# A change to a kernel

A Trainium2 kernel in Tile. Each change is traced through the code before it is run; then its result is given, and at the end why.

## The inputs

From the reference program:

~~~python
D_MODEL = 2048
BATCH = 1
SEQ = 256
DEPTH = 1
DIFF_HEADS = 8
DIFF_D = 64
NSA_HEADS = 8
NSA_KV = 2
NSA_GROUP = NSA_HEADS // NSA_KV
NSA_DK = 128
NSA_DV = 128
CMP_LEN = 32
CMP_STRIDE = 16
CMP_HIDDEN = 256
SLC_LEN = 64
SLC_TOPK = 16
WINDOW = 512
N_BUCKETS = 32
MAX_DISTANCE = 128
D_FF = 5632
CONV_W = 3
Q_BLOCK = 128
EPS = 1e-6
NEG = -1e30
FORCE = 1e30
TINY = 1e-30
DIFF_QK = DIFF_HEADS * 2 * DIFF_D
DIFF_V = DIFF_HEADS * 2 * DIFF_D
NSA_Q = NSA_HEADS * NSA_DK
NSA_K = NSA_KV * NSA_DK
NSA_V = NSA_KV * NSA_DV
N_GATES = NSA_HEADS * 3
SPLIT_SIZES = (DIFF_QK, DIFF_QK, DIFF_V, NSA_Q, NSA_K, NSA_V, NSA_K, NSA_V, NSA_K, NSA_V, N_GATES)
IN_COLS = 2 * DIFF_QK + DIFF_V + NSA_Q + 3 * (NSA_K + NSA_V) + N_GATES
MIX_WIDTH = DIFF_HEADS * 2 * DIFF_D + NSA_HEADS * NSA_DV
N_MIXERS = 2
N_A_LAYERS = (DEPTH + N_MIXERS - 1) // N_MIXERS
N_B_LAYERS = DEPTH // N_MIXERS
HGRN_EXPAND = 128
HGRN_HEADS = D_MODEL // HGRN_EXPAND
HGRN_KEY_DIM = HGRN_HEADS * HGRN_EXPAND
def setup_inputs(seed=0):
    out = dict(first_inputs(seed))
    for name, value in second_inputs(seed + 1).items():
        if name != "x":
            out[name + "_2"] = value
    return out
def setup_inputs(seed=0):
    import zlib
    import numpy as np
    out = dict(_drawn_inputs(seed))
    spreads = {}
    factors = {'lambda_q2': 51.384,
     'cmp_pos_k': 8.0,
     'conv_b': 5.499,
     'hgrn_gnorm_2': 16.437,
     'norm_pre_mix_2': 3.585,
     'norm_post_mix_2': 4.931,
     'norm_pre_ffn_2': 4.331,
     'norm_post_ffn_2': 23.139}
    for name, (base, spread) in spreads.items():
        noise = np.random.default_rng([zlib.crc32(name.encode()), seed]).standard_normal(out[name].shape)
        drawn = base * np.exp(spread * noise) if base else spread * noise
        out[name] = __import__('jax').numpy.asarray(drawn.astype(out[name].dtype))
    for name, factor in factors.items():
        out[name] = (out[name] * factor).astype(out[name].dtype)
    return out
~~~

## The kernel

This version passes the check below. Parts that the changes do not touch are left out, as marked.

~~~python
import math
from collections import deque
from contextlib import ExitStack
import numpy as np
import concourse.bass as bass
import concourse.tile as tile
from concourse import mybir
from concourse._compat import with_exitstack
F32 = mybir.dt.float32
F32R = mybir.dt.float32r
I32 = mybir.dt.int32
AF = mybir.ActivationFunctionType
ALU = mybir.AluOpType
AX = mybir.AxisListType
P = 128
T = 256
D = 2048
KB = D // P
DFF = 5632
FB = DFF // P
EPS = 1e-6
NEG = -1e30
TINY = 1e-30
LAM_INIT = 0.8 - 0.6 * math.exp(-0.3 * 0)
NCMP = 15
WAVE = 8
CH = 512
UNIT = 1024
VW = [408, 384, 384, 384]
LEVELS = [1, 2, 4, 8, 16, 32, 64]
LOAD_AHEAD = 4
SPLIT_AHEAD = 2
TICK = 4
STAG = 1
def view(t, off, dims):
    a = t if isinstance(t, bass.AP) else t[:]
    return bass.AP(tensor=a.tensor, offset=a.offset + off, ap=[list(a.ap[0])] + [list(d) for d in dims])
class Background:
    def __init__(self):
        self.tasks = deque()
        self.count = 0
    def add(self, gen):
        self.tasks.append(gen)
    def step(self):
        for _ in range(len(self.tasks)):
            g = self.tasks.popleft()
            try:
                next(g)
                self.tasks.append(g)
            except StopIteration:
                pass
    def tick(self):
        self.count += 1
        if self.count % TICK == 0:
            self.step()
    def flush(self):
        while self.tasks:
            self.step()
class Permits:
    def __init__(self, n):
        self.free = n
    def enter(self, n=1):
        while self.free < n:
            yield
        self.free -= n
    def leave(self, n=1):
        self.free += n
class Operand:
    def __init__(self, hi, lo, ready=False):
        self.hi, self.lo = hi, lo
        self.ready = set(range(FB)) if ready else set()
class Weights:
    def __init__(self, nc, units, ws, wh, wl):
        self.nc, self.units = nc, units
        self.ws, self.wh, self.wl = ws, wh, wl
        self.cur = self.loaded = self.done = 0
        self.raw, self.halves = {}, {}
    def load(self, i):
        ap, nkb, ncols = self.units[i]
        t = self.ws.tile([P, UNIT], F32, name="ws")[:, :nkb * ncols]
        for c in self.pieces(i):
            self.nc.sync.dma_start(t[:, c], ap[:, c])
        self.raw[i] = t
    def pieces(self, i):
        n = self.units[i][1] * self.units[i][2]
        m = n if i else n // 2
        return [slice(c, c + m) for c in range(0, n, m)]
    def split(self, i):
        _, nkb, ncols = self.units[i]
        n = nkb * ncols
        h = self.wh.tile([P, UNIT], F32R, name="wh")[:, :n]
        l = self.wl.tile([P, UNIT], F32R, name="wl")[:, :n]
        src = self.raw.pop(i)
        for c in self.pieces(i):
            self.nc.scalar.activation(h[:, c], src[:, c], AF.Copy)
            self.nc.vector.tensor_tensor(l[:, c], src[:, c], h[:, c], op=ALU.subtract)
        self.halves[i] = [t.rearrange("p (k c) -> p k c", k=nkb) for t in (h, l)]
    def ahead(self, i):
        while self.loaded < min(len(self.units), i + 1 + LOAD_AHEAD):
            self.load(self.loaded)
            self.loaded += 1
            if self.done < self.loaded - LOAD_AHEAD + SPLIT_AHEAD:
                self.split(self.done)
                self.done += 1
        while self.done < min(len(self.units), i + 1 + SPLIT_AHEAD):
            self.split(self.done)
            self.done += 1
    def take(self):
        i = self.cur
        self.cur += 1
        self.ahead(i)
        return self.halves.pop(i)
@with_exitstack
def two_blocks(ctx: ExitStack, tc: tile.TileContext, a: dict, out: bass.AP, dbg=None):
    nc = tc.nc
    bg = Background()
    const = ctx.enter_context(tc.tile_pool(name="const", bufs=1))
    small = ctx.enter_context(tc.tile_pool(name="small", bufs=4))
    ws_p = ctx.enter_context(tc.tile_pool(name="ws", bufs=5))
    wh_p = ctx.enter_context(tc.tile_pool(name="wh", bufs=3))
    wl_p = ctx.enter_context(tc.tile_pool(name="wl", bufs=3))
    fr_p = ctx.enter_context(tc.tile_pool(name="fr", bufs=2))
    act_p = ctx.enter_context(tc.tile_pool(name="acts", bufs=1))
    ps_mm = ctx.enter_context(tc.tile_pool(name="ps_mm", bufs=4, space=bass.MemoryType.PSUM))
    ps_bg = ctx.enter_context(tc.tile_pool(name="ps_bg", bufs=4, space=bass.MemoryType.PSUM))
    dram = ctx.enter_context(tc.tile_pool(name="dram", bufs=1, space=bass.MemoryType.DRAM))
# ... lines 127 to 129 left out
    banks = Permits(4)
    lend = [0, False]
    def mm_ps(*cuts):
        if not mm_free.free and lend[0] and banks.free:
            t, owner = bg_ps(), banks
        else:
            while not mm_free.free:
                assert bg.tasks
                bg.step()
            t, owner = ps_mm.tile([P, 512], F32, name="mm"), mm_free
        owner.free -= 1
        if owner is banks:
            lend[0] -= 1
        views = [t[:, a:b] for a, b in cuts]
        left = [len(cuts), owner]
        for v in views:
            mm_use[id(v)] = (v, left)
        return views
    def evacuated(v):
        left = mm_use.pop(id(v))[1]
        left[0] -= 1
        if not left[0]:
            left[1].free += 1
            if left[1] is banks and lend[1]:
                lend[0] += 1
    def bg_ps():
        return ps_bg.tile([P, 512], F32, name="bg")
    units = []
    planned = {}
    def plan(name, count, n, ncols):
        at = planned.get(name, 0)
        planned[name] = at + count
        units.extend((a[name][u], n, ncols) for u in range(at, at + count))
    def plan_f(name):
        plan(name, 2, 8, P)
    def plan_v(name, width, nkb=KB):
        plan(name, nkb // 2, 2, width)
    HSEQ = []
    for h in range(KB):
        if h % 4 == 0:
            HSEQ.append(("v", h // 4))
        HSEQ += [(h, 0), (h, 1), (h, 2)]
        if h < KB - 4:
            HSEQ.append((h, 3))
    HSEQ += [(h, 3) for h in range(KB - 4, KB)]
    HSEQ = HSEQ[1:9] + HSEQ[:1] + HSEQ[9:]
    plan("win_w", KB, WAVE, P)
    plan_v("win_va", VW[0])
    plan("cw1", 16, 4, 2 * P)
    for i in range(8):
        if i in (1, 4, 5):
            plan_v("win_vb", VW[1])
        for j in range(3):
            plan_f("win_f")
    for mix_out, ffn, then in (("wout", "wup", "wdown"), ("hout", "f2in", "f2out")):
        if mix_out == "hout":
            plan("hin_w", KB, WAVE, P)
            for h, j in HSEQ[WAVE:]:
                if h == "v":
                    plan_v("hv", CH)
                else:
                    plan_f("hin")
        plan(mix_out + "_w", KB, 2, CH)
        for c in range(2):
            plan_v(mix_out, CH)
        plan(ffn + "_w", KB, WAVE, P)
        for i in range(2 * FB - WAVE):
            plan_f(ffn)
        for c in range(4):
            plan_v(then, CH, FB)
    W = Weights(nc, units, ws_p, wh_p, wl_p)
    def later(fn, *args, lag=1):
        def gen():
            for _ in range(lag):
                yield
            fn(*args)
        bg.add(gen())
    x = act_p.tile([P, 2, D], F32, name="x")
    def slot(s, name, shape=(P, KB, T), dtype=F32R):
        return act_p.tile(list(shape), dtype, name=name, tag=s)
    ident = const.tile([P, P], F32, name="ident")
    gains = const.tile([P, 4, KB], F32, name="gains")
    half = const.tile([P, 2], F32, name="half")
    nc.vector.memset(half, -0.5)
    ones = const.tile([P, P], F32, name="ones")
    nc.vector.memset(ones, 1.0)
    warm = const.tile([P, 2], F32, name="warm")
    nc.scalar.activation(warm, half, AF.Copy)
    xv = a["x"].rearrange("(t p) d -> p t d", t=2)
    first = ExitStack()
    ac = first.enter_context(tc.tile_pool(name="ac", bufs=1))
    xT = ac.tile([P, KB, T], F32, name="xT", tag="ml")
    nc.sync.dma_start(xT[:, 0:1, :], a["xT"][:, 0:1, :])
    nc.scalar.dma_start(gains, a["gains"])
    W.load(0)
    W.loaded = 1
    for k, n in ((1, 1), (2, 2), (4, 4), (8, 8)):
        nc.scalar.dma_start(xT[:, k:k + n, :], a["xT"][:, k:k + n, :])
    later(nc.sync.dma_start, ident, a["ident"], lag=8)
    def load_const(name, shape, dtype=F32, lag=0):
        t = const.tile(shape, dtype, name="c_" + name)
        if lag:
            later(nc.sync.dma_start, t, a[name], lag=lag)
        else:
            nc.gpsimd.dma_start(t, a[name])
        return t
    convw = load_const("convw", [P, 2 * FB, 3], lag=60)
    convb = load_const("convb", [P, 2 * FB], lag=60)
    f2conv = load_const("f2conv", [P, 2 * FB, 3], lag=60)
    lbr = load_const("lbr", [P, 2, KB], lag=17)
    lb = const.tile([P, 2, KB], F32, name="lb")
    lb1 = const.tile([P, 2, KB], F32, name="lb1")
    def lower_bounds():
        e = small.tile([P, 2, KB], F32, name="lbe", bufs=1)
        nc.vector.tensor_tensor(e, lbr, lbr, op=ALU.subtract)
        nc.scalar.activation(e, e, AF.Exp)
        s = small.tile([P, 2, KB], F32, name="lbs", bufs=1)
        nc.vector.reciprocal(s, e)
        nc.vector.tensor_mul(s, s, e)
        nc.vector.tensor_tensor(lb, s, s, op=ALU.subtract)
        nc.vector.tensor_scalar(lb1, lb, -1.0, 1.0, op0=ALU.mult, op1=ALU.add)
    G_PRE1, G_PREF1, G_PRE2, G_PREF2 = range(4)
    def need(src, k):
        while k not in src.ready:
            assert bg.tasks
            bg.step()
    def block(src):
        ps, = mm_ps((0, T))
        for k0 in range(0, KB, 8):
            h, l = W.take()
            for j in range(8):
                k = k0 + j
                need(src, k)
                nc.tensor.matmul(ps, h[:, j, :], src.hi[:, k, :], start=k == 0, stop=False)
                nc.tensor.matmul(ps, h[:, j, :], src.lo[:, k, :], start=False, stop=False)
                if j % 3 < 2:
                    bg.tick()
            for j in range(8):
                k = k0 + j
                nc.tensor.matmul(ps, l[:, j, :], src.hi[:, k, :], start=False, stop=k == KB - 1)
                if j % 4 == 3:
                    bg.tick()
        return ps
    def wave(src, before=None, after=None):
        pss = []
        for k in range(KB):
            if before:
                before(k)
            h, l = W.take()
            need(src, k)
            sh, sl = src.hi[:, k, :], src.lo[:, k, :]
            for b in range(WAVE):
                first = k == 0 and b % 2 == 0
                if first:
                    pss += mm_ps((0, T), (T, 2 * T))
                nc.tensor.matmul(pss[b], h[:, b, :], sh, start=first, stop=False, skip_group_check=True)
                nc.tensor.matmul(pss[b], h[:, b, :], sl, start=False, stop=False, skip_group_check=True)
                if b % 4 != 3:
                    bg.tick()
                if after and b in (0, 3):
                    after(k, b)
            for b in range(WAVE):
                nc.tensor.matmul(pss[b], l[:, b, :], sh, start=False, stop=k == KB - 1, skip_group_check=True)
                if b % 4 == 3:
                    bg.tick()
        lend[0] = 2
        return pss
    def rows_of(src, k, t, half):
        return (src.lo if half else src.hi)[:, k, t * P:(t + 1) * P]
    def v_unit(pss, src, k0, h, l, n, last):
        for j in range(n):
            need(src, k0 + j)
            for t, ps in enumerate(pss):
                nc.tensor.matmul(ps, rows_of(src, k0 + j, t, 0), h[:, j, :], start=k0 + j == 0, stop=False)
                nc.tensor.matmul(ps, rows_of(src, k0 + j, t, 1), h[:, j, :], start=False, stop=False)
                bg.tick()
        if n > 1:
            bg.tick()
        for j in range(n):
            for t, ps in enumerate(pss):
                nc.tensor.matmul(ps, rows_of(src, k0 + j, t, 0), l[:, j, :], start=False, stop=k0 + j == last)
            bg.tick()
        if n > 1:
            bg.tick()
    def v_chunk(src, width, nkb=KB):
        pss = [mm_ps((0, width))[0] for _ in range(2)]
        for k in range(0, nkb, 2):
            v_unit(pss, src, k, *W.take(), 2, nkb - 1)
        return pss
    def wave_t(src):
        pss = [[mm_ps((0, CH))[0] for _ in range(2)] for _ in range(2)]
        for k in range(KB):
            h, l = W.take()
            for c in range(2):
                v_unit(pss[c], src, k, h[:, c:c + 1, :], l[:, c:c + 1, :], 1, KB - 1)
        lend[0] = 2
        return pss
    def rsqrt_of(ps2, scale, name):
        ms = small.tile([P, 2], F32, name=name + "_ms")
        nc.vector.tensor_scalar(ms, ps2, scale, EPS, op0=ALU.mult, op1=ALU.add)
        r = small.tile([P, 2], F32, name=name + "_r")
        nc.gpsimd.tensor_tensor(r, ms, half, op=ALU.pow)
        return r
    def diagonals(r):
        dg = small.tile([P, 2, P], F32, name="dg", bufs=2)
        nc.vector.tensor_scalar(dg[:, 0, :], ident, r[:, 0:1], None, op0=ALU.mult)
        nc.scalar.activation(dg[:, 1, :], ident, AF.Copy, scale=r[:, 1:2])
        return dg
    def spread(dg):
        ps = bg_ps()[:, :T]
        nc.tensor.matmul(ps, ones, dg.rearrange("p a b -> p (a b)"), start=True, stop=True)
        return ps
    def total(ss, name):
        s2 = small.tile([P, 2], F32, name=name)
        nc.vector.tensor_reduce(s2, ss, axis=AX.X, op=ALU.add)
        return s2
    def head_norm(po, pool):
        ss = small.tile([P, 2], F32, name="hss")
        on = pool.tile([P, 2, P], F32, name="on")
        for t in range(2):
            nc.scalar.activation(on[:, t, :], po[:, t * P:(t + 1) * P], AF.Square, accum_out=ss[:, t:t + 1])
        yield
        rs = rsqrt_of(ss, 1.0 / P, "head")
        yield
        for t in range(2):
# ... lines 355 to 362 left out
        yield
        return pt
    class Front:
        def __init__(self, g, h, xT=None):
            self.g, self.h, self.xT = g, h, xT
            self.ss = small.tile([P, 2, 4], F32, name="fss")
            self.R = self.r = None
        def make(self, k):
            if self.xT is not None:
                ps = self.xT[:, k, :]
            else:
                ps = bg_ps()[:, :T]
                for t in range(2):
                    nc.tensor.transpose(ps[:, t * P:(t + 1) * P], x[:, t, k * P:(k + 1) * P], ident)
            gk = gains[:, self.g, k:k + 1]
            nc.scalar.activation(self.h.hi[:, k, :], ps, AF.Copy, scale=gk)
            nc.vector.scalar_tensor_tensor(self.h.lo[:, k, :], ps, gk, self.h.hi[:, k, :],
                                           op0=ALU.mult, op1=ALU.subtract)
            self.h.ready.add(k)
        def squares(self, c):
            for t in range(2):
                sq = small.tile([P, CH], F32, name="sq", bufs=2)
                nc.scalar.activation(sq, x[:, t, c * CH:(c + 1) * CH], AF.Square, accum_out=self.ss[:, t, c:c + 1])
        def factor(self):
            self.r = rsqrt_of(total(self.ss, "fs"), 1.0 / D, "front")
            self.dg = diagonals(self.r)
        def finish(self):
            self.R = fr_p.tile([P, T], F32, name="R")
            nc.scalar.activation(self.R, spread(self.dg), AF.Copy)
    class Back:
        def __init__(self, name, yg):
            self.yg = yg
            self.gb = slot("B", "gb", (P, D), F32)
            g = a[name]
            nc.gpsimd.dma_start(self.gb, bass.AP(tensor=g.tensor, offset=g.offset, ap=[[0, P], [1, D]]))
            self.ss = small.tile([P, 2, 4], F32, name="bss")
        def square(self, c, t, ps):
            sq = small.tile([P, CH], F32, name="sq", bufs=2)
            nc.scalar.activation(sq, ps, AF.Square, accum_out=self.ss[:, t, c:c + 1])
        def gain(self, c, t, ps):
            cols = slice(c * CH, (c + 1) * CH)
            nc.vector.tensor_mul(self.yg[:, t, cols], ps, self.gb[:, cols])
            evacuated(ps)
        def evac(self, c, pss):
            for t, ps in enumerate(pss):
                self.square(c, t, ps)
                self.gain(c, t, ps)
        def factor(self, pss):
            self.evac(3, pss)
            self.r = rsqrt_of(total(self.ss, "bs"), 1.0 / D, "back")
        def residual(self, o, n):
            for t in range(2):
                xs = x[:, t, o:o + n]
                nc.vector.scalar_tensor_tensor(xs, self.yg[:, t, o:o + n], self.r[:, t:t + 1], xs,
                                               op0=ALU.mult, op1=ALU.add)
    def boundary(back, pss, g, h, xT=None):
        fr = Front(g, h, xT)
        if back:
            back.factor(pss)
            back.residual(0, P)
            fr.make(0)
            back.residual(P, P)
        else:
            fr.make(0)
        def before(k):
            if back and k % 2 == 0 and k < KB - 2:
                back.residual((k + 2) * P, 2 * P)
            if not back and k in (2, 5, 8, 10):
                c = slice((k // 3 if k < 10 else 3) * CH, (k // 3 if k < 10 else 3) * CH + CH)
                nc.scalar.dma_start(x[:, :, c], xv[:, :, c])
        def after(k, b):
            if b == 0:
                if k == 0:
                    fr.make(1)
                return
            if k < KB - 2:
                fr.make(k + 2)
            c = ({4: 0, 7: 1, 10: 2, 13: 3} if back else {6: 0, 9: 1, 12: 2, 14: 3}).get(k)
            if c is not None:
                fr.squares(c)
            if k == KB - 2:
                fr.factor()
            if k == KB - 1:
                fr.finish()
        return fr, wave(h, before, after)
    def out_chunks(src, name, pool, tag):
        pss = wave_t(src)
        back = Back(name, pool.tile([P, 2, D], F32, name="yg", tag=tag))
        for c in range(2):
            later(back.evac, c, pss[c])
        later(back.evac, 2, v_chunk(src, CH))
        pss = v_chunk(src, CH)
        bg.flush()
        return back, pss
    with first:
        hhl = Operand(slot("A", "hh"), slot("B", "hl"))
        mhl = Operand(ac.tile([P, KB, T], F32R, name="mh"), None)
        V = ac.tile([P, 2, sum(VW)], F32, name="V")
        kT = ac.tile([P, 2, 2, T], F32, name="kT")
        pos = ac.tile([P, 2, 32], F32, name="pos")
        later(nc.sync.dma_start, pos, a["pos"], lag=12)
        subln = ac.tile([P, 1], F32, name="subln")
        later(nc.sync.dma_start, subln, a["subln"], lag=13)
        lq = ac.tile([64, 4], F32, name="lq")
        later(nc.sync.dma_start, lq, a["lq"], lag=14)
        cmask = ac.tile([P, 2, 2, NCMP], F32, name="cmask")
        later(nc.sync.dma_start, cmask, a["cmask"], lag=15)
        cw2 = ac.tile([P, 2, 2, P], F32, name="cw2")
        later(nc.sync.dma_start, cw2, a["cw2"], lag=16)
        kcc = ac.tile([P, 2 * NCMP], F32, name="kcc")
        vcc = ac.tile([NCMP, 2, P], F32, name="vcc")
        gate = ac.tile([P, 2, 24], F32, name="gate")
        lam = ac.tile([P, 1], F32, name="lam")
        g08 = ac.tile([P, 1], F32, name="g08")
        bias = ac.tile([P, 16, T], F32, name="bias", tag="bias")
        pcs = [ac.tile([P, 2, P], F32, name=f"pcs{i}") for i in range(2)]
# ... lines 479 to 481 left out
        cm = cp.enter_context(tc.tile_pool(name="cm", bufs=1))
        kcs = cm.tile([P, 2, 2, T], F32, name="kcs")
        bh = [cm.tile([P, 32, 2 * NCMP], F32R, name=f"bh{i}") for i in range(2)]
        bl = [cm.tile([P, 32, 2 * NCMP], F32R, name=f"bl{i}") for i in range(2)]
        relx = cm.tile([33, 16], F32, name="relx")
        nc.vector.memset(relx[32:33, :], NEG)
        later(nc.sync.dma_start, relx[0:32, :], a["relb"], lag=10)
        onehot = cm.tile([33, 384], F32, name="onehot")
        later(nc.sync.dma_start, onehot, a["onehot"], lag=11)
        def setup_small():
            for _ in range(20):
                yield
            ps = bg_ps()
            nc.tensor.matmul(ps[:16, :384], relx, onehot, start=True, stop=True)
            row = cm.tile([16, 384], F32, name="row")
            nc.vector.tensor_copy(row, ps[:16, :384])
            scr = dram.tile([16, P, 384], F32, name="scr")
            yield
            yield
            nc.scalar.dma_start(scr, row[:, None, :].to_broadcast([16, P, 384]))
            for _ in range(20):
                yield
# ... lines 504 to 506 left out
            prod = small.tile([64, 2], F32, name="lprod")
            nc.vector.tensor_mul(prod, lq[:, 0:2], lq[:, 2:4])
            yield
            yield
            ps2 = bg_ps()
            nc.tensor.matmul(ps2[:, 0:2], ones[:64, :], prod, start=True, stop=True)
            e = small.tile([P, 2], F32, name="lexp")
            nc.scalar.activation(e, ps2[:, 0:2], AF.Exp)
            nc.vector.tensor_tensor(lam, e[:, 0:1], e[:, 1:2], op=ALU.subtract)
            nc.vector.tensor_scalar(lam, lam, LAM_INIT, None, op0=ALU.add)
            nc.vector.tensor_scalar(g08, subln, 1.0 - LAM_INIT, None, op0=ALU.mult)
            lower_bounds()
        bg.add(setup_small())
        fr, pss = boundary(None, None, G_PRE1, hhl, xT)
        def evac(dst, ps, scale=1.0):
            nc.vector.scalar_tensor_tensor(dst, ps, scale, fr.R, op0=ALU.mult, op1=ALU.mult)
            evacuated(ps)
        def evac_cmp(i, g, ps):
            evac(kcs[:, i, g, :], ps)
        def gather_blocks(i):
            yield
            yield
            for g in range(2):
                b = cm.tile([P, 32, NCMP], F32, name="blk")
# ... lines 531 to 546 left out
        def gather_all():
            for i in range(2):
                yield from gather_blocks(i)
        bg.add(gather_all())
        have_v = set()
        def evac_v(pss, c):
            o = sum(VW[:c])
            for t in range(2):
                nc.scalar.activation(V[:, t, o:o + VW[c]], pss[t], AF.Copy, scale=fr.r[:, t:t + 1])
                evacuated(pss[t])
            if c == 0:
                nc.scalar.activation(gate, V[:, :, 0:24], AF.Exp, scale=-1.0)
                nc.vector.tensor_scalar(gate, gate, 1.0, None, op0=ALU.add)
                nc.vector.reciprocal(gate, gate)
            have_v.add(c)
        later(evac_v, v_chunk(hhl, VW[0]), 0)
        lend[0] = 0
        mhl.lo = ac.tile([P, KB, T], F32R, name="ml", tag="ml")
# ... lines 565 to 579 left out
        at = hp.enter_context(tc.tile_pool(name="at", bufs=2))
        q3 = hp.enter_context(tc.tile_pool(name="q3", bufs=3))
        state = set()
        def finish_cmp():
            yield
            hg = at.tile([2 * NCMP, 2, T], F32, name="hg", bufs=1)
# ... lines 586 to 594 left out
            hT = at.tile([P, 2, 2, n], F32, name="hT", bufs=1)
# ... lines 596 to 614 left out
        VS = {0: 24, 1: 24 + 256 + 512}
        VD = [24 + 256 + P * i for i in range(4)] + [24 + 256 + 512 + 256 + P * i for i in range(4)]
        def softmax_stats(n):
            return (small.tile([P, n], F32, name="mx"), small.tile([P, n], F32, name="ng"),
                    small.tile([P, n], F32, name="sm"), small.tile([P, n], F32, name="rc"))
        def score_max(dst, ps, b, mx):
            nc.vector.tensor_tensor_reduce(dst, ps, b, scale=1.0, scalar=NEG * 2, op0=ALU.add,
                                           op1=ALU.max, accum_out=mx)
        def inverse(rc, sm):
            nc.vector.tensor_scalar(rc, sm, TINY, None, op0=ALU.max)
            nc.vector.reciprocal(rc, rc)
        def split_out(kb, src, gain=1.0):
            hi, lo = mhl.hi[:, kb, :], mhl.lo[:, kb, :]
            nc.scalar.activation(hi, src, AF.Copy, scale=gain)
            yield
            nc.vector.scalar_tensor_tensor(lo, src, gain, hi, op0=ALU.mult, op1=ALU.subtract)
            mhl.ready.add(kb)
        heads = Permits(4)
        def nsa_head(i, q):
# ... lines 634 to 649 left out
            s_ = at.tile([P, 2, 384], F32, name="s_", bufs=3)
            c_ = at.tile([P, 2, NCMP], F32, name="ncs")
# ... lines 652 to 672 left out
            rg = small.tile([P, 3, 2], F32, name="rg")
# ... lines 674 to 686 left out
            for s in range(2):
# ... lines 688 to 692 left out
                d = at.tile([P, 512], F32, name="pT", bufs=4)
# ... lines 694 to 714 left out
        def diff_head(i, qk):
# ... lines 716 to 725 left out
            s_ = at.tile([P, 2, 384], F32, name="s_", bufs=3)
# ... lines 727 to 751 left out
            aT = at.tile([P, 512], F32, name="pT", bufs=4)
# ... lines 753 to 767 left out
        def start_nsa(i, ps):
            q = q3.tile([P, T], F32, name="nq")
            evac(q, ps, P ** -0.5)
            bg.add(nsa_head(i, q))
        def start_diff(i, ps, qk, j):
            evac(qk[:, j, :], ps, 64 ** -0.5 if j == 0 else 1.0)
            if j == 1:
                bg.add(diff_head(i, qk))
        for i in range(8):
# ... lines 777 to 780 left out
            qk = q3.tile([P, 2, T], F32, name="dqk")
            later(start_diff, i, block(hhl), qk, 0)
            later(start_diff, i, block(hhl), qk, 1)
        back, pss = out_chunks(mhl, "g_post1", ac, "bias")
        hp.close()
        hhl = Operand(slot("A", "hh"), slot("B", "hl"))
        fr, pss = boundary(back, pss, G_PREF1, hhl)
    def ffn(hhl, fr, pss, cw, cb, centred, post):
        with ExitStack() as ph:
            fc = ph.enter_context(tc.tile_pool(name="fc", bufs=1))
            ft = ph.enter_context(tc.tile_pool(name="ft", bufs=4))
            z0 = 1 if centred else 2
            zs = [fc.tile([P, T + 2], F32, name=f"z{i}") for i in range(3)]
            for z in zs:
                nc.vector.memset(z[:, 0:z0], 0.0)
                if centred:
                    nc.vector.memset(z[:, T + 1:], 0.0)
            ahl = Operand(fc.tile([P, FB, T], F32R, name="ah"), fc.tile([P, FB, T], F32R, name="al"))
            gated = {}
            lend[:] = 3, True
            def conv(i, ps):
                while not zs:
                    yield
                z = zs.pop()
                nc.vector.tensor_tensor(z[:, z0:z0 + T], ps, fr.R, op=ALU.mult)
                evacuated(ps)
                yield
                u = ft.tile([P, T], F32, name="u")
                if cb is not None:
                    nc.scalar.activation(u, z[:, 2:2 + T], AF.Identity, scale=cw[:, i, 2:3], bias=cb[:, i:i + 1])
                else:
                    nc.scalar.activation(u, z[:, 2:2 + T], AF.Copy, scale=cw[:, i, 2:3])
                yield
# ... lines 814 to 816 left out
                zs.append(z)
                return u
            def gate_task(i, ps, lag=1):
                for _ in range(lag):
                    yield
                u = yield from conv(i, ps)
                yield
                yield
                s = ft.tile([P, T], F32, name="s", bufs=2)
                nc.scalar.activation(s, u, AF.Silu if centred else AF.Gelu_apprx_tanh)
                gated[i // 2] = s
            def up_task(i, ps, lag=1):
# ... lines 829 to 831 left out
                f = i // 2
                while f not in gated:
                    yield
                nc.vector.tensor_mul(u, gated.pop(f), u)
                yield
                yield
                nc.scalar.activation(ahl.hi[:, f, :], u, AF.Copy)
                yield
                nc.vector.tensor_tensor(ahl.lo[:, f, :], u, ahl.hi[:, f, :], op=ALU.subtract)
                ahl.ready.add(f)
            for i in range(WAVE):
                bg.add((up_task if i % 2 else gate_task)(i, pss[i], 1 + 6 * i))
            for i in range(WAVE, 2 * FB):
                bg.add((up_task if i % 2 else gate_task)(i, block(hhl)))
            back = Back(post, slot("A", "yg", (P, 2, D), F32))
            for c in range(3):
                later(back.evac, c, v_chunk(ahl, CH, FB))
            pss = v_chunk(ahl, CH, FB)
            bg.flush()
            lend[:] = 0, False
        return back, pss
    back, pss = ffn(hhl, fr, pss, convw, convb, False, "g_postf1")
    with ExitStack() as ph:
        hc = ph.enter_context(tc.tile_pool(name="hc", bufs=1))
        hp = ExitStack()
        ht = hp.enter_context(tc.tile_pool(name="ht", bufs=3))
        hhl = Operand(hc.tile([P, KB, T], F32R, name="hh2", tag="hh2"), slot("B", "hl"))
        fr, pss = boundary(back, pss, G_PRE2, hhl)
        mhl = Operand(slot("A", "mh"), hc.tile([P, KB, T], F32R, name="ml2"))
        masks = hc.tile([P, len(LEVELS), P], I32, name="masks")
        nc.gpsimd.dma_start(masks, a["masks"])
        gn = hc.tile([P, 1], F32, name="gn")
        nc.gpsimd.dma_start(gn, a["gnorm"])
        heads = Permits(4)
        have_v = {}
        sigs, inputs = {}, {}
        def gate_in(h, j, ps, lag=1):
# ... lines 869 to 871 left out
            if h not in sigs:
                sigs[h] = ht.tile([P, 4, T], F32, name="sig", bufs=4)
                inputs[h] = set()
            s = sigs[h][:, c, :]
            raw = ht.tile([P, T], F32, name="raw", bufs=4)
            nc.vector.tensor_tensor(raw, ps, fr.R, op=ALU.mult)
            evacuated(ps)
            yield
            nc.scalar.activation(s, raw, AF.Sigmoid)
            yield
            if c < 2:
                nc.vector.tensor_mul(s, raw, s)
            else:
                nc.scalar.activation(s, s, AF.Identity, scale=lb1[:, c - 2, h:h + 1], bias=lb[:, c - 2, h:h + 1])
            inputs[h].add(c)
            if inputs[h] >= {0, 2, 3} and c != 1:
                bg.add(recur(h))
        def recur(h):
            yield from heads.enter()
# ... lines 891 to 894 left out
            lv = ht.tile([P, 4, T], F32, name="lv")
            nc.vector.tensor_scalar(view(lv, 0, [[3 * T, 2], [1, T]]), tot, -1.0, 1.0, op0=ALU.mult, op1=ALU.add)
            ks = ht.tile([P, T], F32, name="ks")
            nc.gpsimd.tensor_add(ks, lv[:, 0, :], lv[:, 3, :])
            nc.vector.tensor_mul(lv[:, 1, :], q, tot[:, 1, :])
            nc.vector.tensor_mul(lv[:, 2, :], q, tot[:, 0, :])
            M = ht.tile([P, 2, T], F32, name="M")
            Md = view(M, 0, [[T + P, 2], [1, P]])
            yield
            kk = ht.tile([P, T], F32, name="kk")
            def keys(m):
                nc.scalar.activation(kk.rearrange("p (b s i) -> p b s i", s=2, i=m),
                                     view(lv, 0, [[2 * m, T // (2 * m)], [3 * T + m, 2], [1, m]]), AF.Copy)
# ... lines 908 to 912 left out
            for t in range(2):
                nc.tensor.matmul(ps[:, t * P:(t + 1) * P], ks[:, t * P:(t + 1) * P], q[:, t * P:(t + 1) * P],
                                 start=True, stop=True)
            yield
            nc.scalar.activation(Md, ps[:, :T].rearrange("p (t s) -> p t s", t=2), AF.Copy)
            banks.leave()
            yield
            for n, m in enumerate(LEVELS):
# ... lines 921 to 923 left out
                for t in range(2):
                    nc.tensor.matmul(ps[:, t * P:(t + 1) * P], kk[:, t * P:(t + 1) * P],
                                     view(lv, T + t * P, [[2 * m, nb], [T + m, 2], [1, m]]), start=True, stop=True)
                nb2 = T // (2 * m)
                nt = ht.tile([P, 2, nb2], F32, name=f"tot{m}")
# ... lines 929 to 945 left out
            ps = bg_ps()
            nc.tensor.matmul(ps[:, :P], lv[:, 0, :P], lv[:, 2, P:], start=True, stop=True)
            nc.tensor.matmul(ps[:, P:T], lv[:, 3, P:], lv[:, 1, :P], start=True, stop=True)
            yield
            nc.scalar.activation(view(M, P, [[1, T]]), ps[:, :T], AF.Copy)
            banks.leave()
            while h // 4 not in have_v:
                yield
            yield
            yield from banks.enter()
            po = bg_ps()
            vt, vo = have_v[h // 4], (h % 4) * P
            for t in range(2):
                for s in range(2):
                    nc.tensor.matmul(po[:, t * P:(t + 1) * P], M[:, s, t * P:(t + 1) * P], vt[:, s, vo:vo + P],
                                     start=s == 0, stop=s == 1)
            yield
            pt = yield from head_norm(po, ht)
            while 1 not in inputs[h]:
                yield
            u = ht.tile([P, T], F32, name="ou")
            nc.vector.scalar_tensor_tensor(u, pt, gn, sig[:, 1, :], op0=ALU.mult, op1=ALU.mult)
            banks.leave()
            yield
            nc.scalar.activation(mhl.hi[:, h, :], u, AF.Copy)
            yield
            nc.vector.tensor_tensor(mhl.lo[:, h, :], u, mhl.hi[:, h, :], op=ALU.subtract)
            mhl.ready.add(h)
            heads.leave()
        def evac_hv(pss, c):
            vt = ht.tile([P, 2, 512], F32, name="vt", bufs=2)
            for t in range(2):
                nc.scalar.activation(vt[:, t, :], pss[t], AF.Copy, scale=fr.r[:, t:t + 1])
                evacuated(pss[t])
            have_v[c] = vt
        for n, (h, j) in enumerate(HSEQ):
            if h == "v":
                later(evac_hv, v_chunk(hhl, 512), j)
            else:
                bg.add(gate_in(h, j, pss[n] if n < WAVE else block(hhl), 1 + n if n < WAVE else 1))
        lend[0] = 0
        back, pss = out_chunks(mhl, "g_post2", hc, "hh2")
        hp.close()
        hhl = Operand(slot("A", "hh"), slot("B", "hl"))
        fr, pss = boundary(back, pss, G_PREF2, hhl)
    back, pss = ffn(hhl, fr, pss, f2conv, None, True, "g_postf2")
    back.factor(pss)
    for o in range(0, D, CH):
        back.residual(o, CH)
        for t in range(2):
            (nc.sync if t else nc.scalar).dma_start(out[t * P:(t + 1) * P, o:o + CH], x[:, t, o:o + CH])
def _constants():
    delta = 255 - np.arange(384)
    n = np.maximum(delta, 0)
    nf = np.maximum(n, 1).astype(np.float32)
    big = 16 + (np.log(nf / np.float32(16)) / np.float32(math.log(8.0)) * np.float32(16)).astype(np.int32)
    bucket = np.where(n < 16, n, np.minimum(big, 31))
    onehot = np.zeros((33, 384), np.float32)
    onehot[np.where(delta >= 0, bucket, 32), np.arange(384)] = 1.0
    q = np.arange(T).reshape(2, P)
    seen = (16 * np.arange(NCMP) + 31)[None, None, :] <= q[:, :, None]
    cmask = np.stack([np.where(seen, 0.0, NEG), seen], 0).astype(np.float32).transpose(2, 0, 1, 3)
    i, j = np.arange(P)[:, None], np.arange(P)[None, :]
    masks = np.stack([((i // (2 * m)) == (j // (2 * m))) & ((i // m) != (j // m)) for m in LEVELS], 1)
    return {
        "onehot": onehot, "cmask": np.ascontiguousarray(cmask),
        "masks": np.ascontiguousarray(masks.astype(np.int32)), "ident": np.eye(P, dtype=np.float32),
    }
def _layout(v):
    def units(w, n, width):
        k, c = w.shape
        u = w.reshape(k // (n * P), n, P, c // width, width).transpose(3, 0, 2, 1, 4)
        return u.reshape(-1, P, n * width)
    def rows(w):
        return w.reshape(-1, P, w.shape[-1]).transpose(1, 0, 2)
    def feats(g):
        return g.reshape(-1, P).T
    o = {}
    o["x"] = v["x"][0]
    o["xT"] = rows(v["x"][0].T)
    w = v["w_in"][0]
    dq, dk, dv, nq, kc, vc, ks, vs, kw, vw, g = np.split(
        w, np.cumsum([1024, 1024, 1024, 1024, 256, 256, 256, 256, 256, 256]), axis=1)
    nw = WAVE * P
    fb = [m[:, P * i:P * i + P] for i in range(8) for m in (nq, dq, dk)]
# ... lines 1031 to 1036 left out
    o["pos"] = np.stack([v["cmp_pos_k"][0].T, v["cmp_pos_v"][0].T], 1)
    o["subln"] = v["diff_subln"][0][:, None]
    o["lq"] = np.stack([v["lambda_q1"][0], v["lambda_q2"][0], v["lambda_k1"][0], v["lambda_k2"][0]], 1)
    o["relb"] = v["rel_bias"]
# ... lines 1041 to 1045 left out
    wo = v["w_out"][0].reshape(2, 8, P, D)[::-1].transpose(1, 0, 2, 3).reshape(D, D)
    o["wout_w"], o["wout"] = units(wo[:, :2 * CH], 1, 2 * CH), units(wo[:, 2 * CH:], 2, CH)
    def paired(w):
        return np.stack([w[..., :DFF].reshape(-1, FB, P), w[..., DFF:].reshape(-1, FB, P)], 2)
    up = paired(v["w_up"][0]).reshape(D, 2 * DFF)
    o["wup_w"], o["wup"] = units(up[:, :nw], 1, nw), units(up[:, nw:], 8, P)
    o["convw"] = paired(v["conv_w"][0]).reshape(3, 2 * FB, P).transpose(2, 1, 0)
    o["convb"] = paired(v["conv_b"]).reshape(2 * FB, P).T
    o["wdown"] = units(v["w_down"][0], 2, CH)
    w = v["hgrn_w_in_2"][0]
    parts = [w[:, D * j:D * j + D].reshape(D, KB, P) for j in (0, 1, 2, 4)]
# ... lines 1057 to 1070 left out
def kernel(**inputs):
# ... lines 1072 to 1076 left out
    aps = {k: nc.dram_tensor(f"in_{k}", v.shape, mybir.dt.from_np(v.dtype), kind="ExternalInput").ap()
           for k, v in arrays.items()}
    out = nc.dram_tensor("out_0", (T, D), F32, kind="ExternalOutput").ap()
# ... lines 1080 to 1084 left out
~~~

## The check

Each version is built for the chip and then run in the instruction-level simulator with its race detector on. The run must end, and the outputs must be finite and agree with the reference within bounds. A version can fail by a data race, a semaphore race, a deadlock, NaN or inf, wrong values, a read of memory that it has not written, or a refusal by the build. The simulator fills memory that was never written with NaN and refuses most reads of bytes that still belong to an earlier tile. Tile gives a tile its slot at its first write; tiles of one tag take their slots in the order in which the code first writes them, while other ready work may be reordered; a deadlock over slots is found when the kernel is built.

## Change 1, to the kernel above

~~~diff
--- before.py
+++ after.py
@@ -166,12 +166,12 @@
         plan(name, nkb // 2, 2, width)
     HSEQ = []
     for h in range(KB):
-        if h % 4 == 0:
+        if h % 4 == 0 and h < KB - 4:
             HSEQ.append(("v", h // 4))
         HSEQ += [(h, 0), (h, 1), (h, 2)]
         if h < KB - 4:
             HSEQ.append((h, 3))
-    HSEQ += [(h, 3) for h in range(KB - 4, KB)]
+    HSEQ += [("v", 3)] + [(h, 3) for h in range(KB - 4, KB)]
     HSEQ = HSEQ[1:9] + HSEQ[:1] + HSEQ[9:]
     plan("win_w", KB, WAVE, P)
     plan_v("win_va", VW[0])
~~~

### Trace

1. The diff, hunk by hunk.
- `if h % 4 == 0 and h < KB - 4` drops `("v", 3)` from its place before `(12, 0)`.
- `HSEQ += [("v", 3)] + [...]` puts it back after `(15, 2)`, before `(12, 3)`. It touches the order of `units`, the moment when `have_v[3]` is set, and the lifetimes of the `ht` tiles and `bg` PSUM tiles that heads 12 to 15 hold until then.

2. Does the weight stream still match its consumers? `for h, j in HSEQ[WAVE:]` plans "hv" at the new place, and `for n, (h, j) in enumerate(HSEQ)` consumes in the same list order. The rotation `HSEQ[1:9] + HSEQ[:1]` sees the same first nine entries. `plan` numbers units by name: the "hv" order stays 0, 1, 2, 3 and the relative order of "hin" is unchanged, so the arrays need no new order. Values and indices close here.

3. Can the Python generators stall? `while h // 4 not in have_v: yield` waits for `later(evac_hv, v_chunk(hhl, 512), j)`. `v_chunk` needs two `mm` tiles and no head's result. `evac_hv` needs a `vt` slot (bufs=2): `vt(3)` follows `vt(1)`, read by heads 4 to 7. `Permits(4)` admits 12 to 15 once head 11 leaves. Generation therefore ends; slots are a separate question.

4. Steps by hand. `block` ticks 6 + 2 times per eight K-blocks, 16 in all, which is 4 steps at `TICK = 4`. Old order: chunk 3 preceded head 12, so head 12 went straight to its `po` matmul. New order: nine blocks follow `(12, 2)`, then `v_chunk`: eight units of 4 + 1 + 2 + 1 = 8 ticks, 64 ticks, 16 steps. `have_v[3]` appears about step 17 after `(15, 2)`. Head 12 then passes one bare `yield` and `banks.enter`, so `po(12)` is written in code order around step 18 or 19.

5. Which tiles do waiting heads hold? `M = ht.tile([P, 2, T], F32, name="M")` takes the pool's `bufs=3`. `M` is last read by `nc.tensor.matmul(po[...], M[:, s, ...], vt[...])`, after the `have_v` wait. Heads 12, 13 and 14 thus own all three slots until `po`. `lv`, `ks` and `kk` have their printed PE reads before the wait, so they drain; `sig` has bufs=4 for four heads, and its slots suffice.

6. When is `M(15)` first written? `gate_in` for `(15, 2)` runs lag, `raw`, `Sigmoid`, then the lower-bound activation, and adds `recur(15)` around step 4. `recur` then writes `lv`, yields, issues the `ks`/`q` matmuls, yields, and writes `nc.scalar.activation(Md, ps[:, :T]...)` around steps 7 to 9. That precedes `po(12)` in the code by about ten steps. Its slot comes only from `M(12)`, released after `po(12)`.

7. Is this alone a cycle? `po(12)` does not read `M(15)`, so the late slot alone is only a delay. The question becomes whether head 15 withholds something that `po(12)` needs.

8. It holds PSUM. The `ps` feeding `Md` is a `bg` tile from `ps_bg` (bufs=4), which cannot be released before the blocked activation. Each trip of `for n, m in enumerate(LEVELS)` fills another `ps`; its masked result has to reach `M(15)`, though the merging lines are left out. `banks.leave()` in Python returns a permit when the instruction is written, not when it executes, so `Permits` does not stop generation. With about three steps per level, steps 9 to 18 write levels 1, 2 and 4. Including the diagonal, that is four `bg` tiles awaiting `M(15)`.

9. `po(12)` is a later `bg` tile, and tiles of one tag are first written in code order. The cycle is: `M(15)` waits for `M(12)`; `M(12)` for `po(12)`; `po(12)` for a `bg` slot; all four slots for writes to `M(15)`. With only three pending tiles it would escape, and the exact yield count per level is unseen.

10. Could data be misread instead? `vt` is still written before `have_v[c] = vt`, and `po` reads that very tile, so the values would hold.

11. Weighing: no fault of indices or values was found. The riskiest new condition is the fourth `M` being opened while three heads await chunk 3, with the four `bg` banks filling behind it. The forecast is a slot deadlock found at build; the uncertainty is how many levels head 15 reaches.

Verdict before the run: it deadlocks (chance of passing: 32 in 100).

### Result

The version deadlocked.

~~~text
DeadlockException: Deadlock detected!
Tile M_18357 (needed by I-18415, InstActivation from kernel.py::917) is waiting for a slot of tag 'M' (without tag= or offset=, a tile's tag is its name) of pool 'ht' (bufs=3); all of that tag's slots are held by M_17558, M_17853, M_18157.
Tile ws_18516 (needed by I-18517, InstDMACopy from kernel.py::82) is waiting for a slot of tag 'ws' (without tag= or offset=, a tile's tag is its name) of pool 'ws' (bufs=5); all of that tag's slots are held by ws_18364, ws_18398, ws_18426, ws_18459, ws_18485.
If the tiles on a line above must be live at the same time, raise bufs= for their tag or give some of them another tag.
  line 1080, in kernel: with tile.TileContext(nc) as tc:
~~~

## Trying a fix

Steps 5 to 9 found it: M_18357, wanted at line 917, is head 15's `M`; M_17558, M_17853 and M_18157 are those of heads 12 to 14. The ws_18516 line is the likely consequence. Four waiting heads need four `M` slots; `raw` can give up the space.

~~~diff
--- before.py
+++ after.py
@@ -874,5 +874,5 @@
                 inputs[h] = set()
             s = sigs[h][:, c, :]
-            raw = ht.tile([P, T], F32, name="raw", bufs=4)
+            raw = ht.tile([P, T], F32, name="raw", bufs=2)
             nc.vector.tensor_tensor(raw, ps, fr.R, op=ALU.mult)
             evacuated(ps)
@@ -899,5 +899,5 @@
             nc.vector.tensor_mul(lv[:, 1, :], q, tot[:, 1, :])
             nc.vector.tensor_mul(lv[:, 2, :], q, tot[:, 0, :])
-            M = ht.tile([P, 2, T], F32, name="M")
+            M = ht.tile([P, 2, T], F32, name="M", bufs=4)
             Md = view(M, 0, [[T + P, 2], [1, P]])
             yield
~~~

`Permits(4)` admits four heads, so four `M` slots let head 15 write its diagonal and free its `bg` banks before `po(12)`. One more `M` costs 2 KiB per partition and two fewer `raw` give 2 KiB back. Each `raw` is last used two steps after its write, before the tile two later needs the slot. The risk left is a second cycle through `bg`, since four heads may now hold `po` together and part of `head_norm` is left out. Chance of passing: 80 in 100.

The patched version passed the check.

The run confirms that four `M` slots and two of `raw` fit and end the deadlock; the patched version was not run on a chip. It cures the fault and keeps chunk 3 late. It gives up slack in `raw`, a cut that no run tested alone. "Each `raw` is last used two steps after its write" is false for `c >= 2`: its only later reader is the `Sigmoid`. `Permits(3)` for these heads is another place, untried.

## Why change 1 failed

A slot is released after its tile's last access. When admitted heads wait for a common input while holding a tile, the tag needs a slot for each of them, unless nothing that the input or the holders' release needs can stand behind the last head's first write. Tile's rule for slots at first write, given with the check, and `Permits(4)` against `bufs=3`, with chunk 3 late, leave `M(15)` without a slot here.

Before the change chunk 3 preceded `(12, 0)`. Each of the last heads could then reach its `po` matmul and release `M` without waiting for a chunk that came later.

A late slot alone is a delay. The message reports waits for `M` and `ws` only, so the circle likely closes on ScalarE: the blocked `nc.scalar.activation(Md, ...)` is traced ahead of later weight splits and of `evac_hv`, which start with or consist of activations on that engine. `po(12)` needs `evac_hv`, and its release is what `M(15)` waits for. The runs do not test this link apart from the slots.

On a chip. The build stops while the instructions are being ordered, so no program exists and nothing reaches a chip.

The trace in hindsight. The forecast was right, and steps 5 and 6 decided it: three `M` slots held by heads 12 to 14, and `M(15)` written during chunk 3.

Step 7's "the late slot alone is only a delay" holds only while nothing that `po(12)` needs is stuck behind the write. The full `ws` slots fit splits stuck on ScalarE.

Step 9 is unsupported: "`po(12)` for a `bg` slot". The message lists no wait for `bg`. Step 8's "levels 1, 2 and 4" rested on left-out lines and a guessed three steps per level. The first part of the try's cause, "Steps 5 to 9 found it", takes that link along with the slots.

Step 4's "around step 18 or 19" is slightly early. `later` yields once on step 17, `evac_hv` runs on step 18, and after the bare `yield` `po(12)` comes on step 20 at the earliest, which changes nothing.

To carry over. When a producer is moved later in a stream, count the waiting consumers' tiles against `bufs`, then check whether the first write lacking a slot can hold up work that the producer or the holders' release still needs, for instance weight splits or an evacuation traced after it on the same engine, or a later tile of a tag that it keeps full.
